# A change to a kernel

A Trainium2 kernel in Tile for eight cores. Each change is traced through the code before it is run; then its result is given, and at the end why.

## The inputs

From the reference program:

~~~python
D_MODEL = 1024
BATCH = 1
SEQ = 512
DEPTH = 1
NSA_HEADS = 8
NSA_KV_HEADS = 2
HEAD_DIM = 64
NSA_WIDTH = NSA_HEADS * HEAD_DIM
KV_WIDTH = NSA_KV_HEADS * HEAD_DIM
POOL_WIDTH = D_MODEL - NSA_WIDTH
POOL_GROUPS = 4
POOL_GROUP_DIM = POOL_WIDTH // POOL_GROUPS
POOL_WINDOWS = (2, 4, 8, 16)
N_GATES = 3 * NSA_HEADS
IN_WIDTH = NSA_WIDTH + 6 * KV_WIDTH + N_GATES + POOL_WIDTH
CMP_BLOCK = 32
CMP_STRIDE = 16
CMP_HIDDEN = 256
SLC_BLOCK = 64
SLC_COUNT = 16
WINDOW = 512
Q_BLOCK = 128
NEG = -1e30
FORCE = 1e6
N_BUCKETS = 32
MAX_DISTANCE = 128
PEER_HEADS = 8
PEER_KEYS = 128
PEER_EXPERTS = PEER_KEYS * PEER_KEYS
PEER_QDIM = 256
PEER_TOPK = 16
TOKEN_CHUNK = 128
ALPHA = (2 * DEPTH) ** 0.25
BETA = (8 * DEPTH) ** -0.25
LN_EPS = 1e-5
kernel_name = "nsa_pool_peer_hybrid_deepnorm"
_drawn_inputs = setup_float32
def setup_float32(seed: int = 0) -> dict:
    key = jax.random.key(0)
    ks = jax.random.split(key, 24)
    nrm = jax.random.normal
    L, D = DEPTH, D_MODEL
    f = CMP_BLOCK * HEAD_DIM
    return {
        "x": nrm(ks[0], (BATCH, SEQ, D), jnp.float32),
        "w_in": nrm(ks[1], (L, D, IN_WIDTH), jnp.float32) * D ** -0.5,
        "rel_table": nrm(ks[2], (N_BUCKETS, NSA_HEADS), jnp.float32) * 0.5,
        "cmp_pe_k": nrm(ks[3], (L, CMP_BLOCK, HEAD_DIM), jnp.float32) * 0.1,
        "cmp_pe_v": nrm(ks[4], (L, CMP_BLOCK, HEAD_DIM), jnp.float32) * 0.1,
        "cmp_k_w1": nrm(ks[5], (L, f, CMP_HIDDEN), jnp.float32) * f ** -0.5,
        "cmp_k_w2": nrm(ks[6], (L, CMP_HIDDEN, HEAD_DIM), jnp.float32) * CMP_HIDDEN ** -0.5,
        "cmp_v_w1": nrm(ks[7], (L, f, CMP_HIDDEN), jnp.float32) * f ** -0.5,
        "cmp_v_w2": nrm(ks[8], (L, CMP_HIDDEN, HEAD_DIM), jnp.float32) * CMP_HIDDEN ** -0.5,
        "pool_w": nrm(ks[9], (L, POOL_GROUPS, POOL_GROUP_DIM, POOL_GROUP_DIM), jnp.float32) * POOL_GROUP_DIM ** -0.5,
        "pool_scale": 1.0 + 0.02 * nrm(ks[10], (L, POOL_WIDTH), jnp.float32),
        "w_out": nrm(ks[11], (L, D, D), jnp.float32) * (D ** -0.5) * BETA,
        "ln1_g": 1.0 + 0.02 * nrm(ks[12], (L, D), jnp.float32),
        "ln1_b": 0.02 * nrm(ks[13], (L, D), jnp.float32),
        "peer_wq": nrm(ks[14], (L, D, PEER_HEADS * PEER_QDIM), jnp.float32) * D ** -0.5,
        "peer_subkeys": nrm(ks[15], (L, 2, PEER_KEYS, PEER_QDIM // 2), jnp.float32) * (PEER_QDIM // 2) ** -0.5,
        "peer_u": nrm(ks[16], (L, PEER_EXPERTS, D), jnp.float32) * D ** -0.5,
        "peer_v": nrm(ks[17], (L, PEER_EXPERTS, D), jnp.float32) * BETA,
        "ln2_g": 1.0 + 0.02 * nrm(ks[18], (L, D), jnp.float32),
        "ln2_b": 0.02 * nrm(ks[19], (L, D), jnp.float32),
    }
def setup_float32(seed=0):
    import zlib
    import numpy as np
    out = dict(_drawn_inputs(seed))
    spreads = {}
    factors = {'cmp_pe_k': 16.272, 'pool_scale': 2.671, 'ln2_g': 8.469, 'ln2_b': 8.28}
    for name, (base, spread) in spreads.items():
        noise = np.random.default_rng([zlib.crc32(name.encode()), seed]).standard_normal(out[name].shape)
        drawn = base * np.exp(spread * noise) if base else spread * noise
        out[name] = __import__('jax').numpy.asarray(drawn.astype(out[name].dtype))
    for name, factor in factors.items():
        out[name] = (out[name] * factor).astype(out[name].dtype)
    return out
def setup_inputs():
    return {k: jnp.asarray(v).astype(jnp.bfloat16) for k, v in setup_float32(0).items()}
~~~

## The kernel

This version passes the check below. Lines that stand in the diff are not repeated here, as marked.

~~~python
import math
import numpy as np
import ml_dtypes
from concourse import mybir
import concourse.bass as bass
AF = mybir.ActivationFunctionType
ALU = mybir.AluOpType
AX = mybir.AxisListType
BF = mybir.dt.bfloat16
F32 = mybir.dt.float32
F16 = mybir.dt.float16
I32 = mybir.dt.int32
GROUPS = [list(range(8))]
CORES = ("core_a", "core_b", "hbm")
ALPHA = 2.0 ** 0.25
EPS = 1e-5
WINDOWS = (2, 4, 8, 16)
RECTS = ((0, 1, 16), (1, 1, 8), (2, 2, 5), (4, 4, 3), (8, 8, 1))
NCAND = sum(na * nb for _, na, nb in RECTS)
def input_shard_spec():
# ... lines 21 to 26 stand in the diff
def _bias_onehot():
    m = np.arange(1024)
    d = 511 - m
    dd = np.maximum(d, 0)
    large = 16 + (np.log(np.maximum(dd, 1).astype(np.float32) / np.float32(16)) / np.float32(math.log(8.0)) * np.float32(16)).astype(np.int32)
    bucket = np.where(dd < 16, dd, np.minimum(large, 31))
    oh = np.zeros((33, 1024), np.float32)
    for j in range(1024):
        oh[bucket[j] if d[j] >= 0 else 32, j] = 1.0
    return oh.astype(ml_dtypes.bfloat16)
def _pool_band():
    out = np.zeros((4, 128, 3, 128), np.float32)
    for w, win in enumerate(WINDOWS):
        s = np.arange(128)[:, None]
        t = np.arange(128)[None, :]
        inside = (s <= t) & (s > t - win)
        out[w, :, 0, :] = inside / np.minimum(t + 1, win) - (s == t)
        out[w, :, 1, :] = inside / win - (s == t)
        out[w, :, 2, :] = ((s - 128) > t - win) / win
    return out.astype(np.float16)
def kernel(tc, ins, outs):
    nc = tc.nc
# ... lines 49 to 75 stand in the diff
            sp.dma_start(out=w[:, :, dst:dst + n], in_=wv[:, :, src])
        wload(256, bass.ds(512 + grp * 64, 64), 64)
        wload(320, bass.ds(640 + grp * 64, 64), 64)
        wload(0, bass.ds(pid * 64, 64), 64)
        wload(64, bass.ds(pid * 64, 64), 64)
        wload(128, bass.ds(768 + grp * 64, 64), 64)
# ... lines 82 to 141 stand in the diff
        iok = wp.tile([128, 4, 128], I32, name="iok")
        pool.iota(iok[:], [[0, 4], [1, 128]], base=0, channel_multiplier=0)
        ioc = wp.tile([128, 4, NCAND], I32, name="ioc")
        off = 0
        for a0, na, nb in RECTS:
            pool.iota(ioc[:, :, off:off + na * nb], [[0, 4], [16, na], [1, nb]], base=16 * a0, channel_multiplier=0)
            off += na * nb
        io16 = wp.tile([128, 64, 16], F16, name="io16")
        pool.iota(io16[:], [[0, 64], [1, 16]], base=0, channel_multiplier=0, allow_small_or_imprecise_dtypes=True)
        grow = wp.tile([1, 1024], BF, name="grow", tag="rr")
        for j in range(2):
# ... lines 153 to 167 stand in the diff
            ps = bank("A", 3)
            for a in range(8):
                pe.matmul(ps[:], w[:, a, col:col + 128], xT[:, a, :], start=a == 0, stop=a == 7)
            if dst == "c":
                dve.tensor_copy(kcv[:, 0:512], ps[:])
            elif dst == "q":
                act.mul(qT[:], ps[:], 0.125)
            else:
                dve.tensor_copy(kT[:], ps[:])
        vz = wp.tile([128, 4, 256], F16, name="vz")
        gts = wp.tile([128, 4, 24], F32, name="gts")
        for i in range(4):
            ps = bank("A", 3)
            for a in range(8):
                pe.matmul(ps[:, 0:280], xT[:, a, 128 * i:128 * i + 128], w[:, a, 384:664], start=a == 0, stop=a == 7)
            dve.tensor_copy(vz[:, i, :], ps[:, 0:256])
            act.copy(gts[:, i, :], ps[:, 256:280])
        gm = wp.tile([128, 12, 8], F32, name="gm")
        dve.tensor_tensor(gm[:], gts[:].rearrange("p i (c h) -> p (i c) h", h=8), gsel[:].unsqueeze(1).to_broadcast([128, 12, 8]), op=ALU.mult)
        gate = wp.tile([128, 4, 3], F32, name="gate")
        dve.tensor_reduce(gate[:].rearrange("p i c -> p (i c)"), gm[:], axis=AX.X, op=ALU.add)
        act.activation(gate[:], gate[:], AF.Exp, scale=-1.0)
        dve.tensor_scalar(gate[:], gate[:], 1.0, None, op0=ALU.add)
        dve.reciprocal(gate[:], gate[:])
        ph = [bank("C", 2, (128, 2, 33)) for _ in range(2)]
        for hf in range(2):
            for pos in range(32):
                for kv in range(2):
                    sl = slice(64 * kv, 64 * kv + 64)
                    pe.matmul(ph[kv][:, hf, :], w1[sl, pos, 128 * hf:128 * hf + 128], kcv[sl, pos:pos + 513:16], start=pos == 0, stop=pos == 31)
        hid = wp.tile([128, 2, 2, 31], F16, name="hid")
        hb = wp.tile([128, 2, 2], F32, name="hb")
        for kv in range(2):
            dve.tensor_copy(hb[:, kv, :], ph[kv][:, :, 32])
            for hf in range(2):
                act.activation(hid[:, kv, hf, :], ph[kv][:, hf, 0:31], AF.Gelu, bias=hb[:, kv, hf:hf + 1])
        kcT = wp.tile([64, 31], F16, name="kcT")
        vcm = wp.tile([31, 64], F16, name="vcm")
        pk = bank("C", 2, (64, 31))
        for hf in range(2):
            pe.matmul(pk[:], w2[:, 0, hf, :], hid[:, 0, hf, :], start=hf == 0, stop=hf == 1)
        dve.tensor_copy(kcT[:], pk[:])
        pv = bank("C", 2, (31, 64))
        for hf in range(2):
            pe.matmul(pv[:], hid[:, 1, hf, :], w2[:, 1, hf, :], start=hf == 0, stop=hf == 1)
        dve.tensor_copy(vcm[:], pv[:])
        cat = wp.tile([128, 512], F16, name="cat")
        pz = bank("B", 2)
        for i in range(4):
            o = pz[:, 128 * i:128 * i + 128]
            pe.matmul(o, vz[:, i, 128:256], band[:, 0 if i == 0 else 1, :], start=True, stop=i == 0)
            if i:
                pe.matmul(o, vz[:, i - 1, 128:256], band[:, 2, :], start=False, stop=True)
        yT = wp.tile([128, 512], F16, name="yT")
        dve.tensor_copy(yT[:], pz[:])
        pq = bank("B", 2)
        pe.matmul(pq[64:128, :], poolw[:], yT[:], start=True, stop=True)
        psf = wp.tile([128, 1], F32, name="psf")
        dve.tensor_copy(psf[64:128, :], psc[64:128, :])
        act.activation(cat[64:128, :], pq[64:128, :], AF.Copy, scale=psf[64:128, :])
        lsum = wp.tile([128, 4, 3], F32, name="lsum")
        pc = bank("C", 2, (128, 4, 31))
        for i in range(4):
            pe.matmul(pc[:, i, :], qT[0:64, 128 * i:128 * i + 128], kcT[:], start=True, stop=False)
            j0 = 415 - 128 * i
            pe.matmul(pc[:, i, :], jrev[:], hank[:, j0:j0 + 481:16], start=False, stop=True)
        mc = wp.tile([128, 4], F32, name="mc")
        dve.tensor_reduce(mc[:], pc[:], axis=AX.X, op=ALU.max)
        dve.tensor_scalar(mc[:], mc[:], -1e20, None, op0=ALU.max)
        sc = wp.tile([128, 4, 31], F32, name="sc")
        dve.tensor_tensor(sc[:], pc[:], mc[:].unsqueeze(2).to_broadcast([128, 4, 31]), op=ALU.subtract)
        pcm = wp.tile([128, 4, 31], F16, name="pcm")
        act.activation(pcm[:], sc[:], AF.Exp)
        dve.tensor_reduce(lsum[:, :, 0], pcm[:], axis=AX.X, op=ALU.add)
# ... lines 242 to 248 stand in the diff
        for i in range(4):
            n = 128 * (i + 1)
            po = bank("C", 2, (128, 3, 64))
            pe.matmul(po[:, 0, :], pcT[:, i, :], vcm[:], start=True, stop=True)
            for a in range(2):
                sl = slice(64 * a, 64 * a + 64)
                ps = bank("A", 3)
                pe.matmul(ps[:, 0:n], qT[sl, 128 * i:128 * i + 128], kT[sl, 0:n], start=True, stop=False)
                pe.matmul(ps[:, 0:n], jrev[:], hank[:, 384 - 128 * i:512], start=False, stop=True)
                nm = tp.tile([128, 1], F32, name="nm", bufs=4)
                dve.tensor_reduce(nm[:], ps[:, 0:n], axis=AX.X, op=ALU.max, negate=True)
                p = tp.tile([128, 512], F16, name="p", bufs=3)
# ... lines 261 to 267 stand in the diff
                    pe.matmul(po[:, 1 + a, :], pT[:, kb, :], vz[:, kb, 64 * a:64 * a + 64], start=kb == 0, stop=kb == i)
            cf = tp.tile([128, 3], F32, name="cf")
            dve.reciprocal(cf[:], lsum[:, i, :])
            dve.tensor_tensor(cf[:], cf[:], gate[:, i, :], op=ALU.mult)
            o1 = tp.tile([128, 64], F32, name="o1")
            dve.tensor_scalar(o1[:], po[:, 0, :], cf[:, 0:1], None, op0=ALU.mult)
            o2 = tp.tile([128, 64], F32, name="o2")
# ... lines 275 to 356 stand in the diff
                dve.max(top[:, half, hp, 0:8], spk[:, hp, :])
                tmp = tp.tile([128, 128], F32, name="tmpm", bufs=4)
                dve.match_replace(tmp[:], top[:, half, hp, 0:8], spk[:, hp, :], -3e38)
                dve.max(top[:, half, hp, 8:16], tmp[:])
        idi = wp.tile([128, 2, 64], I32, name="idi")
        dve.tensor_scalar(idi[:], top[:].rearrange("p a h k -> p a (h k)").bitcast(I32), 127, None, op0=ALU.bitwise_and)
        idf = wp.tile([128, 2, 64], F16, name="idf")
        dve.tensor_copy(idf[:], idi[:])
        cand = wp.tile([128, 4, NCAND], F32, name="cand")
        off = 0
        for a0, na, nb in RECTS:
            dve.tensor_tensor(
                cand[:, :, off:off + na * nb].rearrange("p h (a b) -> p h a b", b=nb),
                top[:, 0, :, a0:a0 + na].unsqueeze(3).to_broadcast([128, 4, na, nb]),
                top[:, 1, :, 0:nb].unsqueeze(2).to_broadcast([128, 4, na, nb]), op=ALU.add)
            off += na * nb
        cpk = wp.tile([128, 4, NCAND], F32, name="cpk")
        dve.scalar_tensor_tensor(cpk[:].bitcast(I32), cand[:].bitcast(I32), -256, ioc[:], op0=ALU.bitwise_and, op1=ALU.bitwise_or)
        best = wp.tile([128, 4, 16], F32, name="best")
        for hp in range(4):
            dve.max(best[:, hp, 0:8], cpk[:, hp, :])
# ... lines 378 to 391 stand in the diff
        dve.tensor_scalar(rki[:, 1, :], bb, 15, None, op0=ALU.bitwise_and)
        rkf = wp.tile([128, 2, 64], F16, name="rkf")
        dve.tensor_copy(rkf[:], rki[:])
        for l in range(2):
            eq = tp.tile([128, 64, 16], F16, name="eq")
            dve.tensor_tensor(eq[:], io16[:], rkf[:, l, :].unsqueeze(2).to_broadcast([128, 64, 16]), op=ALU.is_equal)
            eq4 = eq[:].rearrange("p (h k) a -> p h k a", h=4)
# ... lines 399 to 445 stand in the diff
            for e in range(16):
                pe.matmul(ps[:], v[:, e, 128 * dt_:128 * dt_ + 128], A[:, e, :], start=e == 0, stop=e == 15)
            so = tp.tile([128, 512], F16, name="so", bufs=2)
            act.copy(so[:], ps[:])
            ro = wp.tile([128, 8, 64], F16, name=f"ro{dt_}")
# ... lines 451 to 473 stand in the diff
~~~

## The check

Each version is built for the chip and then run in the instruction-level simulator with its race detector on. The run must end, and the outputs must be finite and agree with the reference within bounds. A version can fail by a data race, a semaphore race, a deadlock, NaN or inf, wrong values, a read of memory that it has not written, or a refusal by the build. The simulator fills memory that was never written with NaN and refuses most reads of bytes that still belong to an earlier tile. Tile gives a tile its slot at its first write; tiles of one tag take their slots in the order in which the code first writes them, while other ready work may be reordered; a deadlock over slots is found when the kernel is built. The race detector takes semaphore waits and drains, with what follows from them, as order. Queue order serves between TensorE's matmuls and transposes, except in the row-tile case below; on another engine it does not order a compute instruction's write after an earlier compute instruction's read, whatever the distance. It also counts as data races, when nothing orders them, two engines on one PSUM bank and 32-partition quadrant, reads included; two matmuls from different row tiles of one tiling mode into one bank and quadrant; and two Pool instructions in which different Q7 cores both read or both write the same 16 partitions, the cores being counted from each operand's start partition. A wait on an engine's compute instruction covers its earlier compute instructions. Most reads of SBUF or PSUM bytes last written under another tensor's name are refused, padding included.

## Change 1, to the kernel above

~~~diff
--- before.py
+++ after.py
@@ -21,6 +21,7 @@
     return {
         "rel_table": (None, CORES),
         "pool_scale": (None, CORES),
+        "peer_wq": (None, None, CORES),
         "peer_u": (None, CORES, None),
         "peer_v": (None, CORES, None),
     }
@@ -49,27 +50,25 @@
     pe, dve, act, pool, sp = nc.tensor, nc.vector, nc.scalar, nc.gpsimd, nc.sync
     x, w_in = ins["x"][0], ins["w_in"][0]
     eye = np.eye(128, dtype=np.float32)
-    a_hi = np.float16(ALPHA)
-    a_lo = np.float16(ALPHA - float(a_hi))
-    pair = np.zeros((128, 128), np.float32)
-    for p in range(128):
-        pair[p, p] = pair[p, (p + 64) % 128] = 0.5
-    c16 = nc.inline_tensor(np.stack([eye, eye * a_hi, eye * a_lo], axis=1).astype(np.float16), name="c16")
+    swap = np.roll(eye, 64, axis=1)
+    c16 = nc.inline_tensor(eye.astype(np.float16), name="c16")
     cJ = nc.inline_tensor(eye[::-1].astype(ml_dtypes.bfloat16), name="cJ")
-    cpair = nc.inline_tensor(pair, name="cpair")
+    cswap = nc.inline_tensor(swap, name="cswap")
     coh = nc.inline_tensor(_bias_onehot(), name="coh")
     cband = nc.inline_tensor(_pool_band(), name="cband")
     csel = nc.inline_tensor(np.eye(8, dtype=np.float32), name="csel")
     gscr = nc.dram_tensor("gscr", [1, 1024], BF)
     pid = sp.partition_id()
     grp = pid // 4
-    pgrp = pid // 2
+    gid = pool.partition_id()
+    gpg = gid // 2
+    def after(inst, dep):
+        tc.add_manual_dep(inst.ins, dep.ins.name, mybir.DependencyInfo(mybir.DependencyClass.Sync, mybir.DependencyReason.DATA), reason="order")
     with tc.sbuf_pool(name="w", bufs=1) as wp, tc.sbuf_pool(name="t", bufs=2) as tp, tc.psum_pool(name="ps", bufs=1) as pp:
         def bank(tag, bufs, shape=(128, 512), dt=F32):
             return pp.tile(list(shape), dt, name=f"ps_{tag}", tag=tag, bufs=bufs)
         xT = wp.tile([128, 8, 512], BF, name="xT", tag="xT")
-        for a in range(8):
-            sp.dma_start_transpose(out=xT[:, a, :], in_=x[:, a * 128:(a + 1) * 128])
+        sp.dma_start_transpose(out=xT[:], in_=x[:, :])
         w = wp.tile([128, 8, 664], BF, name="w", tag="w")
         wv = w_in.rearrange("(a p) c -> p a c", p=128)
         def wload(dst, src, n):
@@ -82,60 +81,57 @@
         wload(192, bass.ds(1024 + grp * 64, 64), 64)
         wload(384, bass.ds(896 + grp * 64, 64), 64)
         wload(448, bass.ds(1152 + grp * 64, 64), 64)
-        wload(512, bass.ds(1304 + pgrp * 128, 128), 128)
+        wload(512, bass.ds(1304 + (pid // 2) * 128, 128), 128)
         wload(640, slice(1280, 1304), 24)
         tab = wp.tile([33, 1], BF, name="tab")
         dve.memset(tab[:], -1e30)
-        act.dma_start(out=tab[0:32, :], in_=ins["rel_table"][:, :])
+        pool.dma_start(out=tab[0:32, :], in_=ins["rel_table"][:, :])
         oh = wp.tile([33, 1024], BF, name="oh", tag="oh")
-        act.dma_start(out=oh[:], in_=coh[:, :])
-        id16 = wp.tile([128, 3, 128], F16, name="id16")
-        act.dma_start(out=id16[:], in_=c16[:, :, :])
+        pool.dma_start(out=oh[:], in_=coh[:, :])
+        pe_n = wp.tile([32, 128], BF, name="pe_n")
+        pool.dma_start(out=pe_n[:, 0:64], in_=ins["cmp_pe_k"][0])
+        pool.dma_start(out=pe_n[:, 64:128], in_=ins["cmp_pe_v"][0])
+        id16 = wp.tile([128, 128], F16, name="id16")
+        pool.dma_start(out=id16[:], in_=c16[:, :])
         jrev = wp.tile([128, 128], BF, name="jrev")
-        act.dma_start(out=jrev[:], in_=cJ[:, :])
-        pe_n = wp.tile([32, 128], BF, name="pe_n")
-        act.dma_start(out=pe_n[:, 0:64], in_=ins["cmp_pe_k"][0])
-        act.dma_start(out=pe_n[:, 64:128], in_=ins["cmp_pe_v"][0])
+        pool.dma_start(out=jrev[:], in_=cJ[:, :])
+        gsel = wp.tile([128, 8], F32, name="gsel")
+        pool.dma_start(out=gsel[:], in_=csel[bass.ds(gid, 1), :].to_broadcast([128, 8]))
+        band = wp.tile([128, 3, 128], F16, name="band")
+        pool.dma_start(out=band[:], in_=cband[bass.ds(gpg, 1), :, :, :].rearrange("o p a c -> p (o a) c"))
+        poolw = wp.tile([128, 64], BF, name="poolw")
+        pool.dma_start(out=poolw[:], in_=ins["pool_w"][0][bass.ds(gpg, 1), :, bass.ds((gid % 2) * 64, 64)].rearrange("o c d -> c (o d)"))
+        psc = wp.tile([128, 1], BF, name="psc")
+        pool.dma_start(out=psc[64:128, :], in_=ins["pool_scale"][:, :].rearrange("o d -> d o"))
         w1 = wp.tile([128, 32, 256], BF, name="w1", tag="w1")
         sp.dma_start(out=w1[0:64, :, :], in_=ins["cmp_k_w1"][0].rearrange("(a p) h -> p a h", p=64))
         sp.dma_start(out=w1[64:128, :, :], in_=ins["cmp_v_w1"][0].rearrange("(a p) h -> p a h", p=64))
         w2 = wp.tile([128, 2, 2, 64], BF, name="w2")
         sp.dma_start(out=w2[:, 0, :, :], in_=ins["cmp_k_w2"][0].rearrange("(a p) h -> p a h", p=128))
         sp.dma_start(out=w2[:, 1, :, :], in_=ins["cmp_v_w2"][0].rearrange("(a p) h -> p a h", p=128))
-        band = wp.tile([128, 3, 128], F16, name="band")
-        sp.dma_start(out=band[:], in_=cband[bass.ds(pgrp, 1), :, :, :].rearrange("o p a c -> p (o a) c"))
-        poolw = wp.tile([128, 64], BF, name="poolw")
-        sp.dma_start(out=poolw[:], in_=ins["pool_w"][0][bass.ds(pgrp, 1), :, bass.ds((pid % 2) * 64, 64)].rearrange("o c d -> c (o d)"))
-        psc = wp.tile([128, 1], BF, name="psc")
-        sp.dma_start(out=psc[64:128, :], in_=ins["pool_scale"][:, :].rearrange("o d -> d o"))
-        gsel = wp.tile([128, 8], F32, name="gsel")
-        sp.dma_start(out=gsel[:], in_=csel[bass.ds(pid, 1), :].to_broadcast([128, 8]))
+        wo = wp.tile([128, 8, 1024], BF, name="wo", tag="wo")
+        for hf in range(2):
+            sp.dma_start(out=wo[64 * hf:64 * hf + 64, :, :], in_=ins["w_out"][0][512 * hf:512 * hf + 512, :].rearrange("(r p) d -> p r d", p=64))
+        wq = wp.tile([128, 8, 256], BF, name="wq")
+        sp.dma_start(out=wq[:], in_=ins["peer_wq"][0].rearrange("(a p) c -> p a c", p=128))
         xo = wp.tile([128, 512], BF, name="xo")
-        for hf in range(2):
-            sp.dma_start(out=xo[64 * hf:64 * hf + 64, :], in_=x[bass.ds(pid * 64, 64), 512 * hf:512 * hf + 512])
-        gb = wp.tile([8, 4, 128], BF, name="gb")
-        for n, k in enumerate(("ln1_g", "ln1_b")):
-            sp.dma_start(out=gb[:, n, :], in_=ins[k][0].rearrange("(a p) -> a p", p=128))
-        g2 = wp.tile([128, 2, 512], BF, name="g2")
-        for n, k in enumerate(("ln2_g", "ln2_b")):
-            for hf in range(2):
-                sp.dma_start(out=g2[64 * hf:64 * hf + 64, n, :], in_=ins[k][:, 512 * hf:512 * hf + 512].to_broadcast([64, 512]))
+        gln = wp.tile([128, 4, 512], BF, name="gln")
+        for hf in range(2):
+            sl = slice(64 * hf, 64 * hf + 64)
+            sp.dma_start(out=xo[sl, :], in_=x[bass.ds(pid * 64, 64), 512 * hf:512 * hf + 512])
+            for n, k in enumerate(("ln1_g", "ln1_b", "ln2_g", "ln2_b")):
+                pool.dma_start(out=gln[sl, n, :], in_=ins[k][:, 512 * hf:512 * hf + 512].to_broadcast([64, 512]))
+        swapm = wp.tile([128, 128], F32, name="swapm")
+        pool.dma_start(out=swapm[:], in_=cswap[:, :])
         skT = wp.tile([128, 2, 128], BF, name="skT")
         for hf in range(2):
             sp.dma_start_transpose(out=skT[:, hf, :], in_=ins["peer_subkeys"][0][hf])
-        uT = wp.tile([128, 8, 2048], BF, name="uT")
-        for a in range(8):
-            sp.dma_start_transpose(out=uT[:, a, :], in_=ins["peer_u"][0][:, a * 128:(a + 1) * 128])
-        wo = wp.tile([128, 8, 1024], BF, name="wo", tag="wo")
-        for hf in range(2):
-            sp.dma_start(out=wo[64 * hf:64 * hf + 64, :, :], in_=ins["w_out"][0][512 * hf:512 * hf + 512, :].rearrange("(r p) d -> p r d", p=64))
-        pairm = wp.tile([128, 128], F32, name="pairm")
-        sp.dma_start(out=pairm[:], in_=cpair[:, :])
-        wq = wp.tile([128, 8, 2048], BF, name="wq", tag="wq")
-        wqv = ins["peer_wq"][0].rearrange("(a p) c -> p a c", p=128)
-        for a in range(8):
-            sp.dma_start(out=wq[:, a, :], in_=wqv[:, a, :])
-        TP = 32
+        uT = [wp.tile([128, 2048], BF, name=f"uT{a}") for a in range(8)]
+        def load_u(a):
+            return sp.dma_start_transpose(out=uT[a][:], in_=ins["peer_u"][0][:, a * 128:(a + 1) * 128])
+        for a in range(4):
+            load_u(a)
+        TP = 16
         NP = 64 // TP
         iot = wp.tile([128, 128, TP], F16, name="iot")
         pool.iota(iot[:], [[1, 128], [0, TP]], base=0, channel_multiplier=0, allow_small_or_imprecise_dtypes=True)
@@ -153,15 +149,15 @@
             pg = bank("A", 3)
             pe.matmul(pg[0:1, :], tab[:], oh[:, 512 * j:512 * j + 512], start=True, stop=True)
             dve.tensor_copy(grow[:, 512 * j:512 * j + 512], pg[0:1, :])
-        act.dma_start(out=gscr[:, :], in_=grow[:])
+        pool.dma_start(out=gscr[:, :], in_=grow[:])
         hank = wp.tile([128, 896], BF, name="hank")
-        act.dma_start(out=hank[:], in_=bass.AP(gscr[:, :].tensor, 0, [[1, 128], [1, 896]]))
+        pool.dma_start(out=hank[:], in_=bass.AP(gscr[:, :].tensor, 0, [[1, 128], [1, 896]]))
         kcv = wp.tile([128, 544], F16, name="kcv")
         qT = wp.tile([128, 512], F16, name="qT")
         kT = wp.tile([128, 512], F16, name="kT")
         ppe = bank("B", 2, (128, 32), BF)
         idb = wp.tile([32, 32], BF, name="idb")
-        dve.tensor_copy(idb[:], id16[0:32, 0, 0:32])
+        dve.tensor_copy(idb[:], id16[0:32, 0:32])
         pe.transpose(ppe[:], pe_n[:], idb[:])
         dve.tensor_copy(kcv[:, 512:544], ppe[:])
         for col, dst in ((256, "c"), (0, "q"), (128, "k")):
@@ -242,7 +238,7 @@
         dve.tensor_scalar(lsum[:, :, 0], lsum[:, :, 0], 1e-30, None, op0=ALU.max)
         pct = bank("C", 2, (31, 4, 128), F16)
         for i in range(4):
-            pe.transpose(pct[:, i, :], pcm[:, i, :], id16[:, 0, :])
+            pe.transpose(pct[:, i, :], pcm[:, i, :], id16[:])
         pcT = wp.tile([31, 4, 128], F16, name="pcT")
         dve.tensor_copy(pcT[:], pct[:])
         pn = bank("D", 1, (64, 512), F16)
@@ -261,7 +257,7 @@
                 act.activation(p[:, 0:n], ps[:, 0:n], AF.Exp, bias=nm[:], accum_out=lsum[:, i, 1 + a:2 + a])
                 pt = bank("B", 2, (128, 4, 128), F16)
                 for kb in range(i + 1):
-                    pe.transpose(pt[:, kb, :], p[:, 128 * kb:128 * kb + 128], id16[:, 0, :])
+                    pe.transpose(pt[:, kb, :], p[:, 128 * kb:128 * kb + 128], id16[:])
                 pT = tp.tile([128, 4, 128], F16, name="pT", bufs=3)
                 dve.tensor_copy(pT[:, 0:i + 1, :], pt[:, 0:i + 1, :])
                 for kb in range(i + 1):
@@ -275,82 +271,69 @@
             dve.scalar_tensor_tensor(o2[:], po[:, 1, :], cf[:, 1:2], o1[:], op0=ALU.mult, op1=ALU.add)
             o3 = tp.tile([128, 64], F16, name="o3")
             dve.scalar_tensor_tensor(o3[:], po[:, 2, :], cf[:, 2:3], o2[:], op0=ALU.mult, op1=ALU.add)
-            pe.transpose(pn[:, 128 * i:128 * i + 128], o3[:], id16[:, 0, :])
+            pe.transpose(pn[:, 128 * i:128 * i + 128], o3[:], id16[:])
         dve.tensor_copy(cat[0:64, :], pn[:])
         crc = wp.tile([128, 8, 64], F16, name="crc")
         with tc.collective(replica_groups=GROUPS, shared_outs=[crc[:]], sems=1) as cc:
             cc.remote_dma_broadcast_einops(crc[:], cat[:].rearrange("p (s f) -> p s f", s=8), remote_sem=cc.sems[0], rearrange="R p S f -> S p R f")
             cc.wait_inc(cc.sems[0], 16, acquire=[crc[:]])
-        def layer_stats(src, tag):
-            st = tp.tile([128, 6], F32, name=f"st{tag}")
-            dve.bn_stats(st[:], src)
-            mv = tp.tile([128, 2], F32, name=f"mv{tag}")
+        def rstd_of(st, groups, tag):
+            pst = bank("C", 2, (128, 6 * groups))
+            pe.matmul(pst[:], swapm[:], st[:, 0:6 * groups], start=True, stop=True)
+            dve.tensor_copy(st[:, 6 * groups:12 * groups], pst[:])
+            mv = wp.tile([128, 2], F32, name=f"mv{tag}")
             dve.bn_aggr(mv[:], st[:])
-            m2 = tp.tile([128, 2], F32, name=f"m2{tag}")
-            dve.tensor_copy(m2[:, 0:1], mv[:, 0:1])
-            dve.scalar_tensor_tensor(m2[:, 1:2], mv[:, 0:1], mv[:, 0:1], mv[:, 1:2], op0=ALU.mult, op1=ALU.add)
-            pst = bank("C", 2, (128, 2))
-            pe.matmul(pst[:], pairm[:], m2[:], start=True, stop=True)
-            ms = tp.tile([128, 2], F32, name=f"ms{tag}")
-            dve.tensor_copy(ms[:], pst[:])
-            vr = tp.tile([128, 3], F32, name=f"vr{tag}")
-            dve.scalar_tensor_tensor(vr[:, 0:1], ms[:, 0:1], ms[:, 0:1], ms[:, 1:2], op0=ALU.mult, op1=ALU.subtract)
-            dve.tensor_scalar(vr[:, 0:1], vr[:, 0:1], -1.0, 0.0, op0=ALU.mult, op1=ALU.max)
-            dve.tensor_scalar(vr[:, 0:1], vr[:, 0:1], EPS, None, op0=ALU.add)
-            dve.memset(vr[:, 1:2], -0.5)
-            pool.tensor_tensor(vr[:, 2:3], vr[:, 0:1], vr[:, 1:2], op=ALU.pow)
-            return ms[:, 0:1], vr[:, 2:3]
+            vr = wp.tile([128, 2], F32, name=f"vr{tag}")
+            pool.tensor_scalar(vr[:, 0:1], mv[:, 1:2], EPS, None, op0=ALU.add)
+            pool.tensor_tensor(vr[:, 1:2], vr[:, 0:1], mhalf[:], op=ALU.pow)
+            return mv[:, 0:1], vr[:, 1:2]
+        mhalf = wp.tile([128, 1], F32, name="mhalf")
+        pool.memset(mhalf[:], -0.5)
         pm = bank("A", 3)
         for r in range(8):
             for hf in range(2):
-                pe.matmul(pm[64 * hf:64 * hf + 64, :], crc[:, r, :], wo[:, r, 512 * hf:512 * hf + 512], start=r == 0, stop=r == 7)
+                mm = pe.matmul(pm[64 * hf:64 * hf + 64, :], crc[:, r, :], wo[:, r, 512 * hf:512 * hf + 512], start=r == 0, stop=r == 7)
+                if r == hf == 0:
+                    for a in range(4, 8):
+                        after(load_u(a), mm)
         rr = wp.tile([128, 512], F32, name="rr", tag="rr")
         dve.scalar_tensor_tensor(rr[:], xo[:], ALPHA, pm[:], op0=ALU.mult, op1=ALU.add)
-        mu, rstd = layer_stats(rr[:], "a")
+        st1 = wp.tile([128, 12], F32, name="st1")
+        dve.bn_stats(st1[:, 0:6], rr[:])
+        mu, rstd = rstd_of(st1, 1, "a")
+        dve.scalar_tensor_tensor(rr[:], rr[:], mu, gln[:, 0, :], op0=ALU.subtract, op1=ALU.mult)
         nrm = wp.tile([128, 512], F16, name="nrm")
-        dve.tensor_scalar(nrm[:], rr[:], mu, rstd, op0=ALU.subtract, op1=ALU.mult)
-        pgb = bank("C", 2, (128, 2, 8), BF)
-        id8 = wp.tile([8, 8], BF, name="id8")
-        dve.tensor_copy(id8[:], id16[0:8, 0, 0:8])
-        for n in range(2):
-            pe.transpose(pgb[:, n, :], gb[:, n, :], id8[:])
-        gbT = wp.tile([128, 2, 8], F32, name="gbT")
-        dve.tensor_copy(gbT[:], pgb[:])
+        dve.scalar_tensor_tensor(nrm[:], rr[:], rstd, gln[:, 1, :], op0=ALU.mult, op1=ALU.add)
         ptr = bank("B", 2, (128, 4, 128), F16)
         for c in range(4):
-            pe.transpose(ptr[:, c, :], nrm[:, 128 * c:128 * c + 128], id16[:, 0, :])
+            pe.transpose(ptr[:, c, :], nrm[:, 128 * c:128 * c + 128], id16[:])
         hT = wp.tile([128, 8, 64], F16, name="hT")
-        for c in range(4):
-            for hf in range(2):
-                dt_ = c + 4 * hf
-                src = ptr[:, c, 64 * hf:64 * hf + 64]
-                if hf == 0:
-                    dve.tensor_scalar(hT[:, dt_, :], src, gbT[:, 0, dt_:dt_ + 1], gbT[:, 1, dt_:dt_ + 1], op0=ALU.mult, op1=ALU.add)
-                else:
-                    act.activation(hT[:, dt_, :], src, AF.Identity, scale=gbT[:, 0, dt_:dt_ + 1], bias=gbT[:, 1, dt_:dt_ + 1])
+        dve.tensor_copy(hT[:].rearrange("p (h c) t -> p c h t", h=2), ptr[:].rearrange("p c (h t) -> p c h t", h=2))
         hall = wp.tile([128, 8, 512], F16, name="hall", tag="xT")
         with tc.collective(replica_groups=GROUPS, shared_outs=[hall[:]], sems=1) as cc:
             cc.remote_dma_broadcast_einops(hall[:], hT[:].rearrange("p a t -> p (a t)"), remote_sem=cc.sems[0], repeat="R p f -> S p R f")
             cc.wait_inc(cc.sems[0], 16, acquire=[hall[:]])
         hv = hall[:].rearrange("p r (a t) -> p a r t", t=64)
-        qh = wp.tile([128, 16, 64], F16, name="qh")
-        for g in range(2):
-            ps = bank("A", 3, (128, 8, 64))
-            for c in range(8):
-                cc_ = 8 * g + c
-                for a in range(8):
-                    pe.matmul(ps[:, c, :], wq[:, a, 128 * cc_:128 * cc_ + 128], hT[:, a, :], start=a == 0, stop=a == 7)
-            dve.tensor_copy(qh[:, 8 * g:8 * g + 8, :], ps[:])
-        v = wp.tile([128, 16, 1024], BF, name="v", tag="wq")
+        qh = wp.tile([128, 2, 512], F16, name="qh")
+        v = wp.tile([128, 16, 1024], BF, name="v")
         vv = ins["peer_v"][0].rearrange("(a p) d -> p a d", p=128)
-        for a in range(8):
-            sp.dma_start(out=v[:, 2 * a:2 * a + 2, :], in_=vv[:, 2 * a:2 * a + 2, :])
+        for half in range(2):
+            ps = bank("A", 3)
+            for a in range(8):
+                mm = pe.matmul(ps[:], wq[:, a, 128 * half:128 * half + 128], hv[:, a, :, :], start=a == 0, stop=a == 7)
+                if half == a == 0:
+                    for c in range(8):
+                        after(sp.dma_start(out=v[:, 2 * c:2 * c + 2, :], in_=vv[:, 2 * c:2 * c + 2, :]), mm)
+            if half:
+                act.copy(qh[:, half, :], ps[:])
+            else:
+                dve.tensor_copy(qh[:, half, :], ps[:])
+        qg = qh[:].rearrange("p l (s g a) -> p l g s a", g=4, a=16)
         top = wp.tile([128, 2, 4, 16], F32, name="top")
         for half in range(2):
             ps = bank("B", 2, (128, 4, 128))
-            for hp in range(4):
-                for hh in range(2):
-                    pe.matmul(ps[64 * hh:64 * hh + 64, hp, :], qh[:, 2 * (4 * hh + hp) + half, :], skT[:, half, :], start=True, stop=True)
+            for g in range(4):
+                pe.matmul(ps[:, g, :], qg[:, half, g, :, :], skT[:, half, :], start=True, stop=True)
             spk = tp.tile([128, 4, 128], F32, name="spk")
             dve.scalar_tensor_tensor(spk[:].bitcast(I32), ps[:].bitcast(I32), -128, iok[:], op0=ALU.bitwise_and, op1=ALU.bitwise_or)
             for hp in range(4):
@@ -378,14 +361,14 @@
             tmp = tp.tile([128, NCAND], F32, name="tmpc", bufs=4)
             dve.match_replace(tmp[:], best[:, hp, 0:8], cpk[:, hp, :], -3e38)
             dve.max(best[:, hp, 8:16], tmp[:])
-        lst = wp.tile([128, 3, 64], F16, name="lst")
+        lst = wp.tile([128, 4, 3, 16], F16, name="lst")
         ge = wp.tile([128, 4, 16], F32, name="ge")
         dve.tensor_tensor(ge[:], best[:], best[:, :, 0:1].to_broadcast([128, 4, 16]), op=ALU.subtract)
         act.activation(ge[:], ge[:], AF.Exp)
         gs = wp.tile([128, 4], F32, name="gs")
         dve.tensor_reduce(gs[:], ge[:], axis=AX.X, op=ALU.add)
         dve.reciprocal(gs[:], gs[:])
-        dve.tensor_tensor(lst[:, 2, :].rearrange("p (h k) -> p h k", k=16), ge[:], gs[:].unsqueeze(2).to_broadcast([128, 4, 16]), op=ALU.mult)
+        dve.tensor_tensor(lst[:, :, 2, :], ge[:], gs[:].unsqueeze(2).to_broadcast([128, 4, 16]), op=ALU.mult)
         rki = wp.tile([128, 2, 64], I32, name="rki")
         bb = best[:].rearrange("p h k -> p (h k)").bitcast(I32)
         dve.tensor_scalar(rki[:, 0, :], bb, 255, 4, op0=ALU.bitwise_and, op1=ALU.logical_shift_right)
@@ -399,47 +382,51 @@
             dve.tensor_tensor(eq4, eq4, idf[:, l, :].rearrange("p (h a) -> p h a", h=4).unsqueeze(2).to_broadcast([128, 4, 16, 16]), op=ALU.mult)
             lo = tp.tile([128, 64], F32, name="lo")
             dve.tensor_reduce(lo[:], eq[:], axis=AX.X, op=ALU.add)
-            dve.tensor_copy(lst[:, l, :], lo[:])
+            dve.tensor_copy(lst[:, :, l, :], lo[:].rearrange("p (h k) -> p h k", k=16))
+        lrc = wp.tile([64, 8, 48], F16, name="lrc")
+        with tc.collective(replica_groups=GROUPS, shared_outs=[lrc[:]], sems=1) as cc:
+            cc.remote_dma_broadcast_einops(lrc[:], lst[:].rearrange("p g l k -> p g (l k)"), remote_sem=cc.sems[0], rearrange="R (S a) g f -> S (g a) R f")
+            cc.wait_inc(cc.sems[0], 16, acquire=[lrc[:]])
         plt = bank("C", 2, (128, 3, 64), F16)
         for l in range(3):
-            for hh in range(2):
-                sl = slice(64 * hh, 64 * hh + 64)
-                pe.transpose(plt[sl, l, :], lst[sl, l, :], id16[sl, 0, sl])
+            pe.transpose(plt[:, l, :], lrc[:, :, 16 * l:16 * l + 16], id16[0:64, 0:64])
         lT = wp.tile([128, 3, 64], F16, name="lT")
         dve.tensor_copy(lT[:], plt[:])
+        wrs = []
+        for j in range(NP):
+            ts = slice(TP * j, TP * j + TP)
+            def bc(l):
+                return lT[:, l, ts].unsqueeze(1).to_broadcast([128, 128, TP])
+            oab = wp.tile([128, 2, 128, TP], F16, name="oab", tag=("wo", "w")[j % 2])
+            oa, ob = oab[:, 0, :, :], oab[:, 1, :, :]
+            dve.tensor_tensor(ob, iot[:], bc(1), op=ALU.is_equal)
+            dve.tensor_tensor(oa, iot[:], bc(0), op=ALU.is_equal)
+            dve.tensor_tensor(oa, oa, bc(2), op=ALU.mult)
+            ws = tp.tile([128, 128, TP], BF, name="ws", bufs=2)
+            for g in range(TP // 4):
+                pw = bank("B", 2, (128, 4, 128))
+                for t in range(4):
+                    pe.matmul(pw[:, t, :], ob[:, :, 4 * g + t], oa[:, :, 4 * g + t], start=True, stop=True)
+                act.copy(ws[:, :, 4 * g:4 * g + 4].rearrange("p i t -> p t i"), pw[:])
+            wr = wp.tile([128, 8, 16 * TP], BF, name=f"wr{j}")
+            with tc.collective(replica_groups=GROUPS, shared_outs=[wr[:]], sems=1) as cc:
+                cc.remote_dma_broadcast_einops(wr[:], ws[:].rearrange("p (s i) t -> p s (i t)", s=8), remote_sem=cc.sems[0], rearrange="R p S f -> S p R f")
+                cc.wait_inc(cc.sems[0], 16, acquire=[wr[:]])
+            wrs.append(wr)
         A = wp.tile([128, 16, 512], BF, name="A", tag="w1")
         for e in range(16):
             ps = bank("A", 3)
             for a in range(8):
-                pe.matmul(ps[:], uT[:, a, 128 * e:128 * e + 128], hv[:, a, :, :], start=a == 0, stop=a == 7)
+                pe.matmul(ps[:], uT[a][:, 128 * e:128 * e + 128], hv[:, a, :, :], start=a == 0, stop=a == 7)
             act.activation(A[:, e, :], ps[:], AF.Gelu)
         for j in range(NP):
-            ts = slice(TP * j, TP * j + TP)
-            def bc(l):
-                return lT[:, l, ts].unsqueeze(1).to_broadcast([128, 128, TP])
-            oab = wp.tile([128, 2, 128, TP], F16, name="oab", tag="wo")
-            oa, ob = oab[:, 0, :, :], oab[:, 1, :, :]
-            dve.tensor_tensor(ob, iot[:], bc(1), op=ALU.is_equal)
-            dve.tensor_tensor(oa, iot[:], bc(0), op=ALU.is_equal)
-            dve.tensor_tensor(oa, oa, bc(2), op=ALU.mult)
-            ws = tp.tile([128, 128, TP], BF, name="ws", bufs=1)
-            for g in range(TP // 4):
-                pw = bank("B", 2, (128, 4, 128))
-                for t in range(4):
-                    pe.matmul(pw[:, t, :], ob[:, :, 4 * g + t], oa[:, :, 4 * g + t], start=True, stop=True)
-                dst = ws[:, :, 4 * g:4 * g + 4].rearrange("p i t -> p t i")
-                if g % 2:
-                    act.copy(dst, pw[:])
-                else:
-                    dve.tensor_copy(dst, pw[:])
-            wr = wp.tile([128, 8, 16 * TP], BF, name=f"wr{j}", tag="w" if j == 0 else f"wr{j}")
-            with tc.collective(replica_groups=GROUPS, shared_outs=[wr[:]], sems=1) as cc:
-                cc.remote_dma_broadcast_einops(wr[:], ws[:].rearrange("p (s i) t -> p s (i t)", s=8), remote_sem=cc.sems[0], rearrange="R p S f -> S p R f")
-                cc.wait_inc(cc.sems[0], 16, acquire=[wr[:]])
-            for e in range(16):
-                av = A[:, e, :].rearrange("p (r t) -> p r t", r=8)[:, :, ts]
-                dve.tensor_tensor(av, av, wr[:, :, TP * e:TP * e + TP], op=ALU.mult)
+            for e in range(0, 16, 4):
+                for r in range(0, 8, 8):
+                    av = A[:, e:e + 4, :].rearrange("p e (r j t) -> p e r j t", r=8, t=TP)[:, :, :, j, :]
+                    for k in range(4):
+                        dve.tensor_tensor(av[:, k], av[:, k], wrs[j][:, :, TP * (e + k):TP * (e + k) + TP], op=ALU.mult)
         py = bank("D", 1)
+        st2 = wp.tile([128, 24], F32, name="st2")
         for dt_ in range(8):
             hf, c = dt_ // 4, dt_ % 4
             ps = bank("A", 3)
@@ -451,23 +438,26 @@
             with tc.collective(replica_groups=GROUPS, shared_outs=[ro[:]], sems=1) as cc:
                 cc.remote_dma_broadcast_einops(ro[:], so[:].rearrange("p (s f) -> p s f", s=8), remote_sem=cc.sems[0], rearrange="R p S f -> S p R f")
                 cc.wait_inc(cc.sems[0], 16, acquire=[ro[:]])
-            o = py[64 * hf:64 * hf + 64, 128 * c:128 * c + 128]
-            pe.matmul(o, hT[:, dt_, :], id16[:, 1, :], start=True, stop=False)
-            pe.matmul(o, hT[:, dt_, :], id16[:, 2, :], start=False, stop=False)
-            for r in range(8):
-                pe.matmul(o, ro[:, r, :], id16[:, 0, :], start=False, stop=r == 7)
+            rs = tp.tile([128, 64], F32, name="rs")
+            dve.tensor_reduce(rs[:], ro[:].rearrange("p r t -> p t r"), axis=AX.X, op=ALU.add)
+            yc = tp.tile([128, 64], F16, name="yc")
+            dve.scalar_tensor_tensor(yc[:], hT[:, dt_, :], ALPHA, rs[:], op0=ALU.mult, op1=ALU.add)
+            pe.matmul(py[64 * hf:64 * hf + 64, 128 * c:128 * c + 128], yc[:], id16[:], start=True, stop=True)
+            if dt_ == 6:
+                dve.bn_stats(st2[:, 0:6], py[:, 0:384])
+        dve.bn_stats(st2[:, 6:12], py[:, 384:512])
+        mu, rstd = rstd_of(st2, 2, "b")
         yy = wp.tile([128, 512], F32, name="yy", tag="rr")
-        dve.tensor_copy(yy[:], py[:])
-        mu, rstd = layer_stats(yy[:], "b")
-        yn = wp.tile([128, 512], F32, name="yn", tag="oh")
-        dve.tensor_scalar(yn[:], yy[:], mu, rstd, op0=ALU.subtract, op1=ALU.mult)
-        dve.tensor_tensor(yn[:], yn[:], g2[:, 0, :], op=ALU.mult)
-        yo = wp.tile([128, 512], BF, name="yo")
-        dve.tensor_tensor(yo[:], yn[:], g2[:, 1, :], op=ALU.add)
-        every = wp.tile([128, 8, 512], BF, name="every", tag="xT")
-        with tc.collective(replica_groups=GROUPS, shared_outs=[every[:]], sems=1) as cc:
-            cc.remote_dma_broadcast_einops(every[:], yo[:], remote_sem=cc.sems[0], repeat="R p f -> S p R f")
-            cc.wait_inc(cc.sems[0], 16, acquire=[every[:]])
+        dve.scalar_tensor_tensor(yy[:], py[:], mu, gln[:, 2, :], op0=ALU.subtract, op1=ALU.mult)
         ov = outs[0][0].rearrange("(r t) d -> t r d", t=64)
-        for hf in range(2):
-            sp.dma_start(out=ov[:, :, 512 * hf:512 * hf + 512], in_=every[64 * hf:64 * hf + 64, :, :])
+        for k in range(2):
+            cs = slice(256 * k, 256 * k + 256)
+            yo = wp.tile([128, 256], BF, name=f"yo{k}")
+            dve.scalar_tensor_tensor(yo[:], yy[:, cs], rstd, gln[:, 3, cs], op0=ALU.mult, op1=ALU.add)
+            every = wp.tile([128, 8, 256], BF, name=f"every{k}")
+            with tc.collective(replica_groups=GROUPS, shared_outs=[every[:]], sems=1) as cc:
+                cc.remote_dma_broadcast_einops(every[:], yo[:], remote_sem=cc.sems[0], repeat="R p f -> S p R f")
+                cc.wait_inc(cc.sems[0], 16, acquire=[every[:]])
+            for hf in range(2):
+                eng = sp if hf == 0 else act
+                eng.dma_start(out=ov[:, :, 512 * hf + 256 * k:512 * hf + 256 * k + 256], in_=every[64 * hf:64 * hf + 64, :, :])
~~~

### Trace

1. Hunks in order.
   - Spec: `peer_wq` is sharded on its last axis.
   - Constants: `c16` becomes [128,128]; `cpair` gives way to `cswap`; `gid`, `gpg` and `after` are new; `xT` is loaded by one transpose.
   - Loads: many move to the Pool queue. `gln` replaces `gb` and `g2`; `wq` becomes [128,8,256]; `uT` becomes eight tiles, four of them loaded late; `TP` = 16, `NP` = 4.
   - `hank`, `idb` and the transposes use the new queue and the 2-D `id16`.
   - Layer norm: `rstd_of`, `mhalf`, `st1`, one copy into `hT`.
   - PEER query: one head per core over 512 tokens; `v` loses tag "wq".
   - Lists: `lst` [128,4,3,16], a new collective into `lrc`, and `plt` from `lrc`.
   - Expert weights: `oab` alternates tags "wo" and "w"; there are four untagged `wr` tiles; `A` moves below them.
   - Tail: `rs`, `yc`, `st2`, two `yo`, two untagged `every`, output on two queues.

2. Query indices. 2048 columns over 8 cores give 256, which is one head: `wq[:, a, 128 * half:...]` covers halves 0 and 1. `qg` splits token = 64s + 16g + a. For g=0 the 128 stationary columns are (s,a) with tokens 64s+a; for g=3 they are 64s+48+a. `ps[:, g, :]` is 128 fp32 columns, and four of them fill one 2 KiB bank. Each matmul is a complete group, so a later `start=True` clears no open partial sum.

3. Lists. `"R (S a) g f -> S (g a) R f"` sends partition 16S+a, group g, to core S, row 16g+a, which is local token 16g+a. `lrc` is 64 × 8 × 48, and all of it is named by the shared output. `pe.transpose(plt[:, l, :], lrc[:, :, 16 * l:16 * l + 16], ...)` gives 128 rows (head, k) by 64 tokens, which is what `bc(l)` needs. How the einops call splits a move that turns a free dim into partitions is builder code not printed; no finding rests on it.

4. Is `rstd_of` right? For "a", `bn_stats` writes columns 0:6, the swap matmul brings the other half's six, and the copy fills 6:12 before `bn_aggr`. For "b", 0:12 comes from 384 and 128 columns, and 12:24 from the swap. At `dt_ == 6`, columns 0:384 have both halves written: hf=0 by trips 0 to 2, hf=1 by trips 4 to 6. Trip 7 writes only 384:512 of rows 64 to 127. Reader and writer share that bank, and Tile serializes same-bank pairs of two engines within a tensor. `mhalf` is set by `pool.memset` before `pow`; Pool operands are all SBUF. Nothing is read unwritten.

5. Do the late transposes meet remote writes? The Trainium skill's hang-debugging page says X-bar transposes in flight with remote writes can hang every DMA ring. `load_u(4)` to `load_u(7)` follow the first `pm` matmul, which needs `crc`, so they stand between the first and second collectives. Tile serializes transposes against remote-DMA sends, so the second send waits. The manual edge starts at an instruction traced after `mm`; the `uT` and `v` slots are fresh, so no slot wait comes back to the matmul. No cycle appears.

6. Multiplication by weights. At j=0, e=0, k=0, `av[:, k]` is [128,8,16] and `wrs[0][:, :, 0:16]` matches; at j=3, e=12, k=3 the slice is 240:256 of 256. `ws` is filled by g=0..3, t=0..3, which covers all 16 tokens. `oab` takes 8192 B in slots of 16384 ("wo") and 10624 ("w"); both halves are written before they are read.

7. Tail indices. `rs` reduces eight senders, `yc` adds ALPHA·h, and its transpose by `id16` lands 64 tokens by 128 columns. `yy[:, cs]` and `gln[:, 3, cs]` agree for k=0 (0:256) and k=1 (256:512). Output columns 512·hf + 256·k cover 0 to 1023 once.

8. Space. Is the loss of shared tags paid for? Tiles of one tag share slots; every other name has its own, for both open pools. Bytes per partition, after the change, large `w` pool tiles:
   - `xT` 8192, `w` 10624, `w1` 16384, `wo` 16384, `uT` 8 × 4096 = 32768, `v` 32768.
   - `wq` 4096, `gln` 4096, `iot` 4096, `wr` 4 × 4096 = 16384, `ro0..7` 8192, `every` 8192.
   - Sum 162176.

9. Remaining `w` pool tiles:
   - `oh` 2048, `iok` 2048, `ioc` 864 (NCAND = 16+8+10+12+8 = 54), `io16` 2048, "rr" 2048, `hank` 1792: 10848.
   - `kcv` 1088, `qT` and `kT` 2048, `vz` 2048, `gts` and `gm` 768, `cat` and `yT` 2048: 8000.
   - `sc` 496, `pcm` 248, `pcT`, `crc`, `nrm`, `hT` 4096, `qh` 2048: 6888.
   - `top` 512, `idi` 512, `idf` 256, `cand` and `cpk` 1728, `best` 256, `lst` 384, `ge` 256, `rki` 512, `rkf` 256, `lrc` 768, `lT` 384: 5824.
   - `yo` 1024, `xo` 1024, `skT` 512, `w2` 512, `band` 768, `poolw` 128, `gsel` 32, `id16`, `jrev`, `pe_n` 768, `swapm` 512: 5280.
   - `hid`, `kcT`, `vcm`, `idb`, `st1`, `st2`, `gate`, `lsum` and the scalars: about 820.
   - Sum about 37660.

10. The `t` pool: `p` 3072, `pT` 3072, `o1` and `o2` 1024, `o3` 256, `spk` 4096, `tmpm` 2048, `tmpc` 864, `eq` 4096, `lo` 512, `ws` 8192, `so` 2048, `rs` 512, `yc` 256, `nm` and `cf` about 40. Sum about 30090. The total is about 229,920 bytes.

11. Against the limit: the Trainium skill's SBUF page gives 224 KiB active and about 208 KiB usable after the descriptor scratch, 212,992 bytes. The total is about 16.9 KB over that, and slightly over the 229,376 active bytes as well, before any padding.

12. Does the same count wrongly refuse the earlier version? Changes: `id16` −512, `gln` against `gb` and `g2` +1024, separate `wq` +4096, `iot` −4096, `gbT` −64, `lrc` +768, `wr` +8192 (16384 against one untagged 8192), `every` +8192, `rs` and `yc` +768, small ones about −80. Net about +18.3 KB, so the earlier total is about 211,630 bytes, under about 212,800 by about 1.2 KB. The count agrees with the passing code and leaves no room for the growth.

13. Weighing. Indices, statistics, bank use and ordering closed on printed lines. The space overrun depends on no schedule and is met while slots are allocated, before any instruction runs. The main reserve is that the allocator might reuse memory of dead tags in a way the tag rule does not describe. The forecast is a build refusal for lack of SBUF space, chiefly from untagged `v` beside `uT`, four `wr` tiles and two `every` tiles.

Verdict before the run: the build refuses it (chance of passing: 24 in 100).

### Result

The version was refused by the build.

~~~text
AssertionError: matmul: the stationary operand (lhsT) lowers to [[1024, 128], [64, 8], [1, 16]], which must be a [K, M] pattern with exactly one free dimension (got 3 dims including the partition dim); slice or rearrange lhsT so its free dims merge (the compiler back end: "RHS AP can only have one free dimension")
~~~

## Trying a fix

The message refuses a stationary operand of [[1024, 128], [64, 8], [1, 16]]. That is `qg[:, half, g, :, :]`: a `qh` partition row is 2 × 512 = 1024 elements, s steps 64 and a steps 1, so two free dims cannot merge. The `qg` line set it off. `lrc[:, :, 16 * l:16 * l + 16]` has the same form, steps 48 and 1, as the data of `pe.transpose`. Storing `qh` as (g s a) at evacuation, and copying `lrc` into a list-major tile, makes both slices contiguous and leaves the head split intact. This refusal came before slots were placed, so the overrun of steps 8 to 11 still stands behind it. The repair therefore also has to share slots: `wr0` with `wq`, `ro` with `uT`, `every` with `wr2` and `wr3`, each pair with disjoint uses.

~~~diff
--- before.py
+++ after.py
@@ -113,5 +113,5 @@
         for hf in range(2):
             sp.dma_start(out=wo[64 * hf:64 * hf + 64, :, :], in_=ins["w_out"][0][512 * hf:512 * hf + 512, :].rearrange("(r p) d -> p r d", p=64))
-        wq = wp.tile([128, 8, 256], BF, name="wq")
+        wq = wp.tile([128, 8, 256], BF, name="wq", tag="wq")
         sp.dma_start(out=wq[:], in_=ins["peer_wq"][0].rearrange("(a p) c -> p a c", p=128))
         xo = wp.tile([128, 512], BF, name="xo")
@@ -127,5 +127,5 @@
         for hf in range(2):
             sp.dma_start_transpose(out=skT[:, hf, :], in_=ins["peer_subkeys"][0][hf])
-        uT = [wp.tile([128, 2048], BF, name=f"uT{a}") for a in range(8)]
+        uT = [wp.tile([128, 2048], BF, name=f"uT{a}", tag=f"uT{a}") for a in range(8)]
         def load_u(a):
             return sp.dma_start_transpose(out=uT[a][:], in_=ins["peer_u"][0][:, a * 128:(a + 1) * 128])
@@ -325,14 +325,15 @@
                     for c in range(8):
                         after(sp.dma_start(out=v[:, 2 * c:2 * c + 2, :], in_=vv[:, 2 * c:2 * c + 2, :]), mm)
+            qd = qh[:, half, :].rearrange("p (g s a) -> p g s a", g=4, a=16)
+            qs = ps[:].rearrange("p (s g a) -> p g s a", g=4, a=16)
             if half:
-                act.copy(qh[:, half, :], ps[:])
+                act.copy(qd, qs)
             else:
-                dve.tensor_copy(qh[:, half, :], ps[:])
-        qg = qh[:].rearrange("p l (s g a) -> p l g s a", g=4, a=16)
+                dve.tensor_copy(qd, qs)
         top = wp.tile([128, 2, 4, 16], F32, name="top")
         for half in range(2):
             ps = bank("B", 2, (128, 4, 128))
             for g in range(4):
-                pe.matmul(ps[:, g, :], qg[:, half, g, :, :], skT[:, half, :], start=True, stop=True)
+                pe.matmul(ps[:, g, :], qh[:, half, 128 * g:128 * g + 128], skT[:, half, :], start=True, stop=True)
             spk = tp.tile([128, 4, 128], F32, name="spk")
             dve.scalar_tensor_tensor(spk[:].bitcast(I32), ps[:].bitcast(I32), -128, iok[:], op0=ALU.bitwise_and, op1=ALU.bitwise_or)
@@ -388,7 +389,9 @@
             cc.remote_dma_broadcast_einops(lrc[:], lst[:].rearrange("p g l k -> p g (l k)"), remote_sem=cc.sems[0], rearrange="R (S a) g f -> S (g a) R f")
             cc.wait_inc(cc.sems[0], 16, acquire=[lrc[:]])
+        lrl = wp.tile([64, 3, 128], F16, name="lrl")
+        dve.tensor_copy(lrl[:].rearrange("p l (r k) -> p r l k", k=16), lrc[:].rearrange("p r (l k) -> p r l k", k=16))
         plt = bank("C", 2, (128, 3, 64), F16)
         for l in range(3):
-            pe.transpose(plt[:, l, :], lrc[:, :, 16 * l:16 * l + 16], id16[0:64, 0:64])
+            pe.transpose(plt[:, l, :], lrl[:, l, :], id16[0:64, 0:64])
         lT = wp.tile([128, 3, 64], F16, name="lT")
         dve.tensor_copy(lT[:], plt[:])
@@ -409,5 +412,5 @@
                     pe.matmul(pw[:, t, :], ob[:, :, 4 * g + t], oa[:, :, 4 * g + t], start=True, stop=True)
                 act.copy(ws[:, :, 4 * g:4 * g + 4].rearrange("p i t -> p t i"), pw[:])
-            wr = wp.tile([128, 8, 16 * TP], BF, name=f"wr{j}")
+            wr = wp.tile([128, 8, 16 * TP], BF, name=f"wr{j}", tag=f"wr{j}" if j else "wq")
             with tc.collective(replica_groups=GROUPS, shared_outs=[wr[:]], sems=1) as cc:
                 cc.remote_dma_broadcast_einops(wr[:], ws[:].rearrange("p (s i) t -> p s (i t)", s=8), remote_sem=cc.sems[0], rearrange="R p S f -> S p R f")
@@ -435,5 +438,5 @@
             so = tp.tile([128, 512], F16, name="so", bufs=2)
             act.copy(so[:], ps[:])
-            ro = wp.tile([128, 8, 64], F16, name=f"ro{dt_}")
+            ro = wp.tile([128, 8, 64], F16, name=f"ro{dt_}", tag=f"uT{dt_}")
             with tc.collective(replica_groups=GROUPS, shared_outs=[ro[:]], sems=1) as cc:
                 cc.remote_dma_broadcast_einops(ro[:], so[:].rearrange("p (s f) -> p s f", s=8), remote_sem=cc.sems[0], rearrange="R p S f -> S p R f")
@@ -455,5 +458,5 @@
             yo = wp.tile([128, 256], BF, name=f"yo{k}")
             dve.scalar_tensor_tensor(yo[:], yy[:, cs], rstd, gln[:, 3, cs], op0=ALU.mult, op1=ALU.add)
-            every = wp.tile([128, 8, 256], BF, name=f"every{k}")
+            every = wp.tile([128, 8, 256], BF, name=f"every{k}", tag=f"wr{k + 2}")
             with tc.collective(replica_groups=GROUPS, shared_outs=[every[:]], sems=1) as cc:
                 cc.remote_dma_broadcast_einops(every[:], yo[:], remote_sem=cc.sems[0], repeat="R p f -> S p R f")
~~~

Both stationary slices become 128 contiguous elements, and token order stays 64s + 16g + a. The shared tags save 4096 + 8192 + 8192 = 20480 bytes and `lrl` adds 768, so about 210,750 bytes remain against about 212,800, some 2 KB of margin by count. New slot waits point only back to finished readers, so no cycle should arise. The main risks are the einops move from a free dim to partitions and a race that the refusal hid. Chance of passing: 57 in 100.

The patched version passed the check.

The run confirms that the version with both operands laid out as single runs and the shared slots builds and passes in the simulator; it was not run on a chip. The patch cures the fault. The `lrl` copy and the shared tags were not tested alone, so the first try's "the overrun of steps 8 to 11 still stands behind it" is a byte count, not a finding of a run. The try's "about 210,750 bytes" is a slip: 229,920 − 20,480 + 768 is about 210,210, which leaves some 2.6 KB of margin by count. Given up: some separate slots, plus one added copy.

## Why change 1 failed

The deciding rule is the message's own: a stationary operand is [K, M] with exactly one free dimension. Two dims that each count more than one element merge only where the outer step equals the inner count times the inner step, and here 16 × 1 is not 64.

The passing kernel was protected because its operands at these two places were single runs: `qh[:, 2 * (4 * hh + hp) + half, :]` and, for the list transpose, `lst[sl, l, :]`, each of 64 elements. A run is not required: `ob[:, :, 4 * g + t]` steps `TP` elements and is still one free dimension. That `lrc[:, :, 16 * l:16 * l + 16]` breaks the same rule as transposed data is likely, not run.

On a chip. The build refuses this version, so no program exists and nothing reaches a chip.

The trace in hindsight. The forecast of a build refusal was right, but by a wrong cause: steps 8 to 12 rested it on SBUF space, and the message names an operand shape.

Step 13 is false for this refusal: "a build refusal for lack of SBUF space". Step 2 worked out exactly the columns (s,a) but tested token indices and the bank only, never whether a stationary operand may have that pattern. Step 3 passed over the same question for `lrc`.

The byte sums in steps 8 to 11 recount closely, to about 230,000. Whether the failing version also overran space stays open: the build stopped on the matmul, and the patched version shares slots worth 20,480 bytes, so its pass does not settle that either.

To carry over. When a change regroups a matmul's stationary operand through `rearrange` or a slice, write its step and count pairs and check that everything after the partition merges into one free dimension. Correct token indices do not show that.
